# A change to a kernel

A Trainium2 kernel in Tile for eight cores. Each change is traced through the code before it is run; then its result is given, and at the end why.

## The inputs

From the reference program:

~~~python
D_MODEL = 1024
BATCH = 1
SEQ = 512
DEPTH = 1
GRID_W = 64
CTX_LEN = 256
N_FOURIER_GROUPS = 4
FOURIER_GROUP = 128
D_FOURIER = N_FOURIER_GROUPS * FOURIER_GROUP
D_RNN = D_MODEL
N_RNN_HEADS = 8
RNN_HEAD = D_RNN // N_RNN_HEADS
CONV_W = 4
CONV_LEFT = 2
LRU_C = 8.0
N_DIRS = 2
COL_F = D_FOURIER
COL_X = COL_F + D_RNN
COL_G = COL_X + D_RNN
COL_A = COL_G + D_MODEL
D_IN = COL_A + D_MODEL
N_EXPERTS = 16
CAPACITY_FACTOR = 2
D_EXPERT = 1536
N_MOD = 6
EPS = 1e-6
POS_MAX_PERIOD = 10000.0
kernel_name = 'hybrid_fourier_rglru_ec_moe_dit'
_drawn_inputs = setup_float32
def setup_float32(seed: int = 0) -> dict:
    key = jax.random.key(0)
    ks = jax.random.split(key, 24)
    f32 = jnp.float32
    def nrm(k, shape, fan_in):
        return jax.random.normal(k, shape, f32) * (fan_in ** -0.5)
    u = jax.random.uniform(ks[10], (DEPTH, N_DIRS, D_RNN), f32, 0.9, 0.999)
    s = u ** (1.0 / LRU_C)
    lru_lambda = jnp.log(s) - jnp.log1p(-s)
    return {
        'x': jax.random.normal(ks[0], (BATCH, SEQ, D_MODEL), f32),
        'c': jax.random.normal(ks[1], (BATCH, D_MODEL), f32),
        'ctx': jax.random.normal(ks[2], (BATCH, CTX_LEN, D_MODEL), f32),
        'c_ctx': jax.random.normal(ks[3], (D_MODEL,), f32),
        'w_ada': nrm(ks[4], (DEPTH, D_MODEL, N_MOD * D_MODEL), D_MODEL),
        'b_ada': 0.01 * jax.random.normal(ks[5], (DEPTH, N_MOD * D_MODEL), f32),
        'norm1_g': 1.0 + 0.02 * jax.random.normal(ks[6], (DEPTH, D_MODEL), f32),
        'norm2_g': 1.0 + 0.02 * jax.random.normal(ks[7], (DEPTH, D_MODEL), f32),
        'w_in': nrm(ks[8], (DEPTH, D_MODEL, D_IN), D_MODEL),
        'w_four': nrm(ks[9], (DEPTH, D_FOURIER, D_MODEL), D_FOURIER),
        'conv_w': nrm(ks[11], (DEPTH, CONV_W, D_RNN), CONV_W),
        'conv_b': 0.01 * jax.random.normal(ks[12], (DEPTH, D_RNN), f32),
        'lru_lambda': lru_lambda,
        'lru_wa': nrm(ks[13], (DEPTH, N_DIRS, N_RNN_HEADS, RNN_HEAD, RNN_HEAD), RNN_HEAD),
        'lru_ba': 0.01 * jax.random.normal(ks[14], (DEPTH, N_DIRS, D_RNN), f32),
        'lru_wi': nrm(ks[15], (DEPTH, N_DIRS, N_RNN_HEADS, RNN_HEAD, RNN_HEAD), RNN_HEAD),
        'lru_bi': 0.01 * jax.random.normal(ks[16], (DEPTH, N_DIRS, D_RNN), f32),
        'w_lru': nrm(ks[17], (DEPTH, D_RNN, D_MODEL), D_RNN),
        'w_out': nrm(ks[18], (DEPTH, D_MODEL, D_MODEL), D_MODEL),
        'w_router': nrm(ks[19], (DEPTH, D_MODEL, N_EXPERTS), D_MODEL),
        'w_gate_e': nrm(ks[20], (DEPTH, N_EXPERTS, D_MODEL, D_EXPERT), D_MODEL),
        'w_up_e': nrm(ks[21], (DEPTH, N_EXPERTS, D_MODEL, D_EXPERT), D_MODEL),
        'w_down_e': nrm(ks[22], (DEPTH, N_EXPERTS, D_EXPERT, D_MODEL), D_EXPERT),
        'final_g': 1.0 + 0.02 * jax.random.normal(ks[23], (D_MODEL,), f32),
    }
def setup_float32(seed=0):
    import zlib
    import numpy as np
    out = dict(_drawn_inputs(seed))
    spreads = {}
    factors = {'norm2_g': 5.38, 'conv_b': 3.648, 'lru_ba': 8.0, 'lru_bi': 8.0, 'final_g': 2.96}
    for name, (base, spread) in spreads.items():
        noise = np.random.default_rng([zlib.crc32(name.encode()), seed]).standard_normal(out[name].shape)
        drawn = base * np.exp(spread * noise) if base else spread * noise
        out[name] = __import__('jax').numpy.asarray(drawn.astype(out[name].dtype))
    for name, factor in factors.items():
        out[name] = (out[name] * factor).astype(out[name].dtype)
    return out
def setup_inputs():
    return {k: jnp.asarray(v).astype(jnp.bfloat16) for k, v in setup_float32(0).items()}
~~~

## The kernel

This version passes the check below. Parts that the changes do not touch are left out, as marked.

~~~python
import math
import numpy as np
import ml_dtypes
from concourse import mybir
import concourse.bass as bass
F32 = mybir.dt.float32
F32R = mybir.dt.float32r
BF = mybir.dt.bfloat16
F16 = mybir.dt.float16
ALU = mybir.AluOpType
AF = mybir.ActivationFunctionType
AX = mybir.AxisListType
G8 = [list(range(8))]
R8 = ("core_a", "core_b", "hbm")
# ... lines 15 to 21 stand in the diff
    "wz_x": 126976, "ctx_sb": 90112, "mask": 194560, "wai": 113664, "wz_f": 187392, "wz_g": 195584, "dtf": 159744, "wz_gf": 185344, "wz_gr": 130048,
    "posrs": 211776, "poscs": 211520, "wr": 211264, "w_or": 179200, "w_four": 112640, "w_lru": 157696, "w_oc": 145408, "cols": 147968, "mhalf": 212352,
    "mod1": 72960, "AA": 129696, "wzr_x": 86016, "sq": 77824, "cjunk": 70656, "cssq": 115712, "h": 0, "BB": 72704, "bhl": 212256, "wzr_f": 119808, "zp0":
    191488, "zp1": 205824, "idf": 209952, "dg": 203776, "wzr_g": 136192, "war": 201728, "dft_c": 132096, "wzr_gf": 108544, "wzr_gr": 140288, "cst":
    210976, "dft_t": 69632, "dgc": 114688, "hc": 169984, "rsl": 183296, "wg00": 95232, "wg01": 163840, "wg02": 151552, "wg03": 101376, "wg04": 148480,
    "wg05": 133120, "wg06": 123904, "wg07": 116736, "zb": 212192, "zt": 77824, "sA": 212416, "hba": 212448, "xs": 144384, "ztf": 77824, "ur": 198656,
    "wu00": 160768, "wu01": 166912, "wu02": 113664, "wu03": 154624, "wu04": 89088, "wu05": 169984, "fz": 80896, "thr0": 206880, "a0": 86016, "om0": 61440,
    "thr1": 82944, "a1": 191488, "om1": 77824, "ztg": 187392, "ti0": 92160, "ti1": 173056, "am2": 64512, "h0": 201728, "gcs": 136192, "ge": 35840, "h1":
    32768, "fmy": 40960, "wu06": 176128, "wu07": 126976, "wd00": 65536, "wd01": 119808, "wd02": 81920, "wd03": 77824, "wd04": 61440, "wd05": 72704,
    "wg10": 130048, "wg11": 136192, "wg12": 139264, "q": 37888, "qh": 39936, "ql": 15360, "hzb": 41472, "zt_gf": 6144, "th_gf": 4096, "zt_gr": 8192,
    "th_gr": 0, "worT": 2048, "xsl": 10240, "mod2": 193792, "g1h": 34368, "A2": 194048, "awr": 32768, "gwr": 33280, "gwrb": 14848, "tmpb": 33792, "tmpc":
    14336, "awrs": 34304, "slc": 34400, "dd": 6144, "y": 12288, "bcb": 76800, "wos": 8192, "wg13": 142336, "wg14": 98304, "wg15": 92160, "wg16": 86016,
    "wg17": 107520, "wu10": 69632, "wu11": 110592, "wu12": 104448, "lx": 27648, "y2": 24576, "yb": 26624, "vv": 28224, "bwr": 28160, "lp": 27904, "junk":
    193536, "sqp": 12288, "lg": 25600, "x2b": 24576, "x2f": 183296, "rs2": 194080, "mx": 26112, "sc": 25856, "sm": 26144, "so": 194144, "wu13": 57344,
    "wu14": 54272, "wu15": 157696, "wu16": 145408, "wu17": 51200, "cmp": 36864, "rsum": 194112, "rk": 194176, "pg": 60416, "xg": 179200, "xgt": 189440,
    "wd10": 8192, "wd11": 45056, "wd12": 24576, "wd13": 30720, "sg00": 196608, "hid": 173056, "sob": 194208, "p01": 190464, "sg01": 195584, "pct": 36864,
    "gs": 38912, "pcta": 0, "oa": 14336, "sq3a": 193920, "x3a0": 191488, "x3a1": 181248, "x3a2": 185344, "x3a3": 187392, "sg02": 37888, "oT": 16384,
    "sg10": 18432, "sg11": 19456, "sg12": 20480, "os_": 18432, "x3": 8192, "sq3": 11264, "x3g": 10240, "rs3": 11296, "of": 16384}
def input_shard_spec():
    return {
        "c": (None, R8),
        "c_ctx": (R8,),
        "w_ada": (None, R8, None),
        "w_four": (None, None, R8),
        "conv_w": (None, None, R8),
        "conv_b": (None, R8),
        "lru_lambda": (None, None, R8),
# ... lines 49 to 52 left out
        "w_lru": (None, None, R8),
# ... lines 54 to 61 left out
def _tables():
# ... lines 63 to 81 left out
    a1 = 2 * np.pi * ((i[:, None] * i[None]) % 128) / 128
    dft_c = np.concatenate([np.cos(a1), np.sin(a1)], 1) / np.sqrt(128)
# ... lines 84 to 89 left out
def kernel(tc, ins, outs):
    nc = tc.nc
    V, S, P, T, D = nc.vector, nc.scalar, nc.gpsimd, nc.tensor, nc.sync
    out = outs[0]
    pid = nc.partition_id()
    tabs = {k: nc.inline_tensor(v, name="tab_" + k) for k, v in _tables().items()}
# ... lines 96 to 98 left out
    with tc.sbuf_pool(name="pp", bufs=1) as pool, tc.psum_pool(name="ps", bufs=1) as psp, tc.manual_schedule():
        def sb(name, shape, dt=F32):
            if REC is not None:
                return REC(name, shape, dt, pool.tile(shape, dt, name=name, offset=0))
            return pool.tile(shape, dt, name=name, offset=OFFS[name])
        def ps(name, bank, shape=(128, 512), dt=F32):
            return psp.tile(list(shape), dt, name=name, offset=2048 * bank)
        def dma(eng, o, i):
            return eng.dma_start(out=o, in_=i)
        def bc(ap, shape):
            return ap.to_broadcast(shape)
        crow = sb("crow", [128, 2], BF)
        w_ada = sb("w_ada", [128, 6144], BF)
        dma(D, w_ada[:, 0:2048], ins["w_ada"][0][:, 0:2048])
        S.dma_start(out=crow[:, 0:1], in_=ins["c"].rearrange("o (p a) -> (o p) a", a=1), allow_slow_non_contiguous=True)
        S.dma_start(out=crow[:, 1:2], in_=ins["c_ctx"].rearrange("(p a) -> p a", a=1), allow_slow_non_contiguous=True)
        S.preload_act_table_set("natural_log_exp_and_others")
        rows = sb("rows", [128, 128], BF)
        P.memset(rows[:], 0.0)
        lamc = sb("lamc", [128, 2], BF)
        identb_t = sb("identb", [128, 128], BF)
        identb = lambda: identb_t[:]
        dma(D, identb_t[:], tabs["identb"][:, :])
        x_sb = sb("x_sb", [128, 4, 1024], BF)
# ... lines 123 to 132 stand in the diff
        dma(D, pkh[:], tabs["pkh"][:, :])
        D.dma_start(out=lamc[:], in_=ins["lru_lambda"][0].rearrange("d p -> p d"), allow_slow_non_contiguous=True)
        dma(P, rows[48:56, :], ins["norm1_g"].rearrange("o (a b) -> (o a) b", b=128))
        dma(P, rows[0:48, :], ins["b_ada"].rearrange("o (a b) -> (o a) b", b=128))
        dma(P, rows[72:76, :], ins["conv_w"][0])
        dma(P, rows[76:77, :], ins["conv_b"][:, :])
        dma(P, rows[79:81, :], ins["lru_ba"][0])
        dma(P, rows[81:83, :], ins["lru_bi"][0])
        dma(P, rows[56:64, :], ins["norm2_g"].rearrange("o (a b) -> (o a) b", b=128))
        dma(P, rows[64:72, :], ins["final_g"].rearrange("(a b) -> a b", b=128))
        ones = sb("ones", [128, 128], BF)
        V.memset(ones[:], 1.0)
        epst = sb("epst", [128, 1])
        V.memset(epst[:], 1e-6)
        onef = sb("onef", [128, 128])
        V.memset(onef[:], 1.0)
        wsrc = sb("wsrc", [128, 512], BF)
        V.memset(wsrc[:], 0.0)
        def warm(n, bank=7, cols=512):
            j = ps("warm", bank)
            for _ in range(n):
                T.matmul(j[:, 0:cols], ones[:], wsrc[:, 0:cols], start=True, stop=True)
        def gate_pe(ap, n, bank):
            j = ps("warm", bank)
            T.matmul(j[0:ap.shape[1], 0:4], ap, ap[:, 0:4], start=True, stop=True)
            warm(n, bank)
        AGP = "R p f -> S p R f"
        ag1 = sb("ag1", [128, 8, 32])
        ag2 = sb("ag2", [128, 8, 32])
        fall = sb("fall", [128, 8, 256], F16)
        qha = sb("qha", [128, 8, 512], BF)
# ... lines 164 to 172 stand in the diff
            cc.remote_dma_broadcast_einops(dst, src, remote_sem=sem, repeat=pat, **kw)
        def recv(dst, sem):
            cc.wait_inc(sem, 16, acquire=[dst])
        warm(9)
        cs = sb("cs", [128, 2])
        ce = sb("ce", [128, 2])
        V.tensor_copy(cs[:], crow[:])
        V.tensor_scalar(ce[:], cs[:], -1.0, 80.0, ALU.mult, ALU.min)
        S.activation(ce[:], ce[:], AF.Exp)
        spa = sb("spa", [128, 2])
        spb = sb("spb", [128, 2])
        sA = sb("sA", [128, 2])
        hba = sb("hba", [128, 4])
        V.tensor_scalar(ce[:], ce[:], 1.0, None, ALU.add)
        V.reciprocal(ce[:], ce[:])
        V.tensor_tensor(cs[:], cs[:], ce[:], ALU.mult)
# ... lines 189 to 198 stand in the diff
        am1 = sb("am1", [128, 16, 2])
        V.tensor_reduce(am1[:].rearrange("p a b -> p (a b)"), ap1[:].rearrange("p j (n h) -> p (j n) h", h=2), AX.X, ALU.add)
        send(ag1[:], am1[:].rearrange("p a b -> p (a b)"), sm1)
# ... lines 202 to 207 stand in the diff
        w_in = ins["w_in"][0].rearrange("(k p) c -> p k c", p=128)
        wz = {}
        offs = {"x": pid * 128 + 512, "f": (pid // 2) * 128, "g": pid * 128 + 1536, "gf": pid * 128 + 2560, "gr": pid * 128 + 3584}
        def load_wz(nm):
            wz[nm] = sb("wz_" + nm, [128, 8, 128], BF)
            return dma(D, wz[nm][:], w_in[:, :, bass.ds(offs[nm], 128)])
        lx_i = load_wz("x")
        if True:
            tc.add_manual_dep(lx_i.ins, pkb_i.ins.name, mybir.DependencyInfo(mybir.DependencyClass.Sync, mybir.DependencyReason.DATA), reason="after the ada exchange")
        ctx_sb = sb("ctx_sb", [128, 2, 1024], BF)
        for i in range(2):
            dma(D, ctx_sb[:, i], ins["ctx"][0][128 * i:128 * (i + 1), :])
        idf = sb("idf", [128, 128])
        cst = sb("cst", [128, 68])
        identf = lambda: idf[:]
        mask = sb("mask", [128, 512], BF)
        P.memset(mask[:, 128:512], 1.0)
        wai = sb("wai", [128, 4, 128], BF)
# ... lines 226 to 230 left out
        dtf = sb("dtf", [128, 2, 256], F16)
# ... lines 232 to 235 left out
        posrs = sb("posrs", [16, 128], BF)
        poscs = sb("poscs", [128, 128], BF)
        dma(D, posrs[:], tabs["posrf"][:, bass.ds(pid * 128, 128)])
        dma(D, poscs[:], tabs["poscf"][:, bass.ds(pid * 128, 128)])
        wr = sb("wr", [128, 8, 16], BF)
        dma(D, wr[:], ins["w_router"][0].rearrange("(k p) e -> p k e", p=128))
        w_or = sb("w_or", [128, 1024], BF)
        dma(D, w_or[:], ins["w_out"][0][bass.ds(pid * 128, 128), :])
        w_four = sb("w_four", [128, 4, 128], BF)
        dma(D, w_four[:], ins["w_four"][0].rearrange("(k p) e -> p k e", p=128))
        w_lru = sb("w_lru", [128, 8, 128], BF)
        dma(D, w_lru[:], ins["w_lru"][0].rearrange("(p k) e -> p k e", p=128))
        w_oc = sb("w_oc", [128, 8, 128], BF)
        dma(D, w_oc[:], ins["w_out"][0].rearrange("(k p) e -> p k e", p=128)[:, :, bass.ds(pid * 128, 128)])
        wts, wq = {}, []
        for e in range(2):
            for nm in ("g", "u", "d"):
# ... lines 253 to 259 stand in the diff
                    t = sb(f"w{nm}{e}{k}", [128, 12, 256], BF)
                    src = ins["w_down_e"][0, e].rearrange("(f p) d -> p f d", p=128)[:, :, 256 * k:256 * (k + 1)]
                    m, n = 12, 3
                elif nm == "d":
                    t = sb(f"w{nm}{e}{k}", [128, 2, 1024], BF)
                    src = ins["w_down_e"][0, e, 256 * k:256 * (k + 1), :].rearrange("(k p) d -> p k d", p=128)
                    m, n = 2, 2
                else:
                    t = sb(f"w{nm}{e}{k}", [128, 1536], BF)
                    src = ins["w_gate_e" if nm == "g" else "w_up_e"][0, e, 128 * k:128 * (k + 1), :]
                    m, n = 1536, 2
# ... lines 271 to 278 stand in the diff
            p = ps(f"xt{k}", k % 4)
            pt, st = (pk16[:, 0:512], pk16[:, 512:1024]) if k < 4 else (pkb[:, 0:512], pkb[:, 512:1024])
            kk = k % 4
            T.matmul(p[:], pt[:, 128 * kk:128 * (kk + 1)], st, start=True, stop=False)
            for i in range(4):
                T.matmul(p[:, 128 * i:128 * (i + 1)], x_sb[:, i, 128 * k:128 * (k + 1)], identb(), start=False, stop=(i == 3))
                if i < 3:
                    warm(fill[i])
# ... lines 287 to 294 left out
        warm(3, cols=256)
        xts = [xt(0, (2, 3, 3)), xt(1)]
        rt_ps = ps("rt_ps", 5, (128, 128))
        T.matmul(rt_ps[:], rows[:], identb(), start=True, stop=True)
        xts += [xt(2), xt(3)]
        warm(2)
        cols = sb("cols", [128, 128])
        V.tensor_copy(cols[:], rt_ps[:])
        cjunk = sb("cjunk", [128, 1024], BF)
        cssq = sb("cssq", [128, 2])
# ... lines 305 to 310 stand in the diff
        AA = sb("AA", [128, 2, 8])
        BB = sb("BB", [128, 2, 8])
        for n in range(2):
            V.scalar_tensor_tensor(AA[:, n], mod1[:, 8:16, n], 1.0, cols[:, 8:16], ALU.add, ALU.add)
            V.tensor_tensor(AA[:, n], AA[:, n], cols[:, 48:56], ALU.mult)
        h = sb("h", [128, 8, 512], F32R)
        hc = sb("hc", [128, 8, 256], F32R)
        sq = sb("sq", [128, 8, 512], BF)
# ... lines 319 to 321 left out
        rsl = sb("rsl", [128, 512])
        zp0 = sb("zp0", [128, 516], F32R)
        zp1 = sb("zp1", [128, 260], F32R)
        dg = sb("dg", [128, 4, 128], F32R)
        war = sb("war", [128, 4, 128], F32R)
        dft_c = sb("dft_c", [128, 256], F32R)
        dft_t = sb("dft_t", [128, 8, 256], F32R)
# ... lines 329 to 345 left out
        for k in range(8):
# ... lines 347 to 350 left out
            if k == 1:
                bhl = sb("bhl", [128, 8, 2, 2], BF)
# ... lines 353 to 356 left out
            if k == 2:
# ... lines 358 to 360 left out
                P.tensor_scalar(zp0[:, 0:2], onef[:, 0:2], 0.0, None, ALU.mult)
                P.tensor_scalar(zp0[:, 514:516], onef[:, 0:2], 0.0, None, ALU.mult)
                P.tensor_scalar(zp1[:, 0:2], onef[:, 0:2], 0.0, None, ALU.mult)
                P.tensor_scalar(zp1[:, 258:260], onef[:, 0:2], 0.0, None, ALU.mult)
                P.tensor_copy(idf[:], pkh[:, 0:128])
                for kd in range(4):
                    P.tensor_scalar(dg[:, kd], identf(), cols[:, 72 + kd:73 + kd], None, ALU.mult)
                P.tensor_copy(wzr["g"][:], wz["g"][:])
                P.tensor_copy(war[:], wai[:])
                P.tensor_copy(dft_c[:], pkf[:])
                P.tensor_copy(wzr["gf"][:], wz["gf"][:])
# ... lines 372 to 389 stand in the diff
                    V.scalar_tensor_tensor(dgc[:, i, 1], identb(), cssq[:, i:i + 1], dgc[:, i, 0], ALU.mult, ALU.subtract)
            if k >= 4:
                square(k)
            zmm1(zx[:], "x", k, h)
            T.matmul(ssq[:], ones[:], sq[:, k], start=(k == 0), stop=(k == 7))
# ... lines 395 to 398 left out
        for k in range(8):
            src = cts[k // 2][:, 256 * (k % 2):256 * (k % 2) + 256]
            if k == 5:
                S.activation(hc[:, k], src, AF.Copy, scale=AA[:, 1, k:k + 1])
            else:
                V.tensor_scalar(hc[:, k], src, AA[:, 1, k:k + 1], None, ALU.mult)
            zmm1(zxc[:], "x", k, hc)
            if k == 5:
# ... lines 407 to 412 stand in the diff
            t = zbp[nms[0]] = ps("zb_ps" + nms[0], bank, (128, len(nms), 4))
            for c, nm in enumerate(nms):
                for k in range(8):
                    T.matmul(t[:, c], wz[nm][:, k], bhl[:, k].rearrange("p a b -> p (a b)"), start=(k == 0), stop=(k == 7))
        def zbred(ci, nm, n=1):
            V.tensor_reduce(zb[:, ci:ci + n], zbp[nm][:].rearrange("p c (n h) -> p c n h", h=2), AX.X, ALU.add)
# ... lines 419 to 425 stand in the diff
        zmm(z_f, "f", range(4))
        z_g = ps("z_g", 4)
        zbred(0, "x")
        zt = sb("zt", [128, 512])
        V.tensor_tensor(zt[:, 0:512], zx[:], rsl[:], ALU.mult)
        S.activation(zp1[:, 2:258], zxc[:], AF.Identity, bias=zb[:, 0, 1:2])
        S.activation(zp0[:, 2:514], zt[:, 0:512], AF.Identity, bias=zb[:, 0, 0:1])
        zbred(1, "f", 2)
        V.tensor_scalar(spb[:], spb[:], 0.0, None, ALU.max)
# ... lines 435 to 440 stand in the diff
            T.matmul(cv[:, 512:1024], dg[:, k], zp0[:, k:k + 512], start=(k == 0), stop=(k == 3))
        for k in range(4):
            T.matmul(cv[:, 256:512], dg[:, k], zp1[:, k:k + 256], start=(k == 0), stop=(k == 3))
        zmm(z_f, "f", range(4, 8))
        ztf = sb("ztf", [128, 512])
        V.tensor_tensor(ztf[:], z_f[:], rsl[:], ALU.mult)
        ur = sb("ur", [128, 768], F32R)
        S.activation(ur[:], cv[:, 256:1024], AF.Identity, bias=cols[:, 76:77])
# ... lines 449 to 454 stand in the diff
            T.matmul(p[:, 512:1024], war[:, w], ur[:, 256:768], start=True, stop=True)
            T.matmul(p[:, 256:512], war[:, w], ur[:, 0:256], start=True, stop=True)
            gp[nm] = p
        a_, om, ti = {}, {}, {}
        for d in range(2):
# ... lines 460 to 462 left out
            S.activation(t[:], gp[f"r{d}"][:, 256:1024], AF.Tanh, bias=hba[:, d:d + 1], scale=0.5)
            S.activation(a_[d][:], t[:], AF.Exp, bias=sA[:, d:d + 1], scale=sA[:, d:d + 1])
            P.tensor_tensor(om[d][:], a_[d][:], a_[d][:], ALU.mult)
# ... lines 466 to 471 left out
        ztg = sb("ztg", [128, 512])
# ... lines 473 to 480 left out
        gcs = sb("gcs", [128, 4, 256], F32R)
# ... lines 482 to 489 left out
        am2 = sb("am2", [128, 32])
# ... lines 491 to 499 left out
        h0 = sb("h0", [128, 768])
        h1 = sb("h1", [128, 768])
# ... lines 502 to 504 left out
        ge = sb("ge", [128, 512])
# ... lines 506 to 514 left out
        fmy = sb("fmy", [128, 256], F16)
# ... lines 516 to 520 left out
        qh = sb("qh", [128, 512], BF)
        ql = sb("ql", [128, 512], BF)
# ... lines 523 to 531 left out
        hzb = sb("hzb", [128, 2])
        zbred(3, "gf", 2)
        V.tensor_scalar(hzb[:], zb[:, 3:5, 0], 0.5, None, ALU.mult)
        zt_, th = {}, {}
        for i, (nm, p) in enumerate((("gf", z_gf), ("gr", z_gr))):
            zt_[nm] = sb("zt_" + nm, [128, 512])
            V.tensor_tensor(zt_[nm][:], p[:], rsl[:], ALU.mult)
            th[nm] = sb("th_" + nm, [128, 512])
            S.activation(th[nm][:], zt_[nm][:], AF.Tanh, bias=hzb[:, i:i + 1], scale=0.5)
        worT = sb("worT", [128, 8, 128], BF)
        for j in range(2):
            p = ps(f"wo{j}", 2 - j, (128, 4, 128))
            for i in range(4):
# ... lines 545 to 551 stand in the diff
            T.matmul(xsl_ps[:, 128 * i:128 * (i + 1)], xs[:, i], identb(), start=False, stop=(i == 3))
        xsl = sb("xsl", [128, 512])
        S.activation(xsl[:], xsl_ps[:], AF.Copy)
        yf = ps("yf", 5)
        for k in range(4):
            T.matmul(yf[:], w_four[:, k], fall[:, 2 * k:2 * k + 2].rearrange("p a b -> p (a b)"), start=(k == 0), stop=(k == 3))
        y = sb("y", [128, 512])
        mod2 = sb("mod2", [128, 32])
        V.tensor_reduce(mod2[:], ag2[:].rearrange("p r f -> p f r"), AX.X, ALU.add)
        V.tensor_tensor(mod2[:], mod2[:], cols[:, 16:48], ALU.add)
        g1h = sb("g1h", [128, 8])
        V.tensor_scalar(g1h[:], mod2[:, 0:8], 0.5, None, ALU.mult)
        A2 = sb("A2", [128, 8])
        V.scalar_tensor_tensor(A2[:], mod2[:, 16:24], 1.0, cols[:, 56:64], ALU.add, ALU.mult)
        awr = sb("awr", [128, 8, 16])
        gwr = sb("gwr", [128, 8, 16])
        gwrb = sb("gwrb", [128, 8, 32], BF)
        tmpb = sb("tmpb", [128, 8, 16])
        tmpc = sb("tmpc", [128, 8, 32], BF)
# ... lines 571 to 573 left out
        V.tensor_copy(gwrb[:, :, 0:16], gwr[:])
        V.tensor_tensor(gwrb[:, :, 16:32], gwr[:], gwrb[:, :, 0:16], ALU.subtract)
        V.tensor_tensor(tmpb[:], wr[:], ex(mod2[:, 8:16]), ALU.mult)
        V.tensor_copy(tmpc[:, :, 0:16], tmpb[:])
        V.tensor_tensor(tmpc[:, :, 16:32], tmpb[:], tmpc[:, :, 0:16], ALU.subtract)
        awrs = sb("awrs", [128, 16])
        V.tensor_copy(awrs[:], awr[:, bass.ds(pid, 1), :].rearrange("p a b -> p (a b)"))
        slc = sb("slc", [128, 2])
        V.tensor_copy(slc[:, 0:1], g1h[:, bass.ds(pid, 1)])
        V.tensor_copy(slc[:, 1:2], cols[:, bass.ds(pid + 64, 1)])
        dd = sb("dd", [128, 2, 128])
# ... lines 585 to 590 stand in the diff
        bc_ps = ps("bc_ps", 2, (128, 2, 128))
        for i in range(2):
            T.matmul(bc_ps[:, i], onef[:], dd[:, i], start=True, stop=True)
        bcb = sb("bcb", [128, 2, 128])
        V.tensor_copy(bcb[:], bc_ps[:])
        wos = sb("wos", [128, 8, 128], BF)
        V.tensor_tensor(wos[:], w_oc[:], bcb[:, 0:1].to_broadcast([128, 8, 128]), ALU.mult)
        wload(8)
        for k in range(8):
            T.matmul(yr[:], w_lru[:, k], qla[:, k], start=False, stop=(k == 7))
# ... lines 601 to 609 left out
        lx = sb("lx", [128, 4, 16])
        S.activation(lx[:], lx_ps[:], AF.Copy)
        warm(6, bank=0)
        y2 = sb("y2", [128, 512])
        yb = sb("yb", [128, 512], BF)
# ... lines 615 to 619 left out
        vv = sb("vv", [128, 16])
        V.tensor_reduce(vv[:], v_ps[:].rearrange("p (h e) -> p e h", h=2), AX.X, ALU.add)
        bwr = sb("bwr", [128, 16])
# ... lines 623 to 626 left out
        lp = sb("lp", [128, 4, 16])
# ... lines 628 to 630 left out
        recv(la[:], smp)
        x2p = [ps(f"x2p{i}", 4 + i, (128, 128)) for i in range(4)]
        sqp = sb("sqp", [128, 4])
        junk = sb("junk", [128, 128], BF)
        for i in range(4):
            T.matmul(x2p[i][:], xsl[:, 128 * i:128 * (i + 1)], identf(), start=True, stop=False)
        warm(2, bank=1)
        for i in range(4):
            for k in range(8):
                T.matmul(x2p[i][:], ya[:, k, 128 * i:128 * (i + 1)], wos[:, k], start=False, stop=(k == 7))
            S.activation(junk[:], x2p[i][:], AF.Square, accum_out=sqp[:, i:i + 1])
# ... lines 642 to 676 stand in the diff
            V.tensor_tensor(so[:], sc[:, :, bass.ds(pid * 2, 2)], sm[:].rearrange("p (a o) -> p a o", o=1).to_broadcast([128, 4, 2]), ALU.mult)
            rsb = []
            for e in range(2):
                sp_ = ps(f"sp{e}", (0, 7)[e])
                for i in range(4):
                    T.matmul(sp_[:, 128 * i:128 * (i + 1)], so[:, i, e:e + 1].to_broadcast([128, 128]), identf(), start=True, stop=True)
                rsb.append(sp_)
                if e == 0:
# ... lines 685 to 691 stand in the diff
        pg = sb("pg", [128, 2, 4, 64], BF)
# ... lines 693 to 699 stand in the diff
            V.tensor_tensor(rsum[:, e], cst[:, 64:68], rsum[:, e], ALU.subtract)
        def place(e):
            rk_ps = ps(f"rk_ps{e}", 2 + e, (128, 4))
            for i in range(4):
# ... lines 704 to 726 stand in the diff
        def ffn_in(e, b):
            pgu = []
            for nm in ("g", "u"):
                p = ps(f"p{nm}{e}{b}", 4 + nb[0] % 4, (128, 4, 64))
                nb[0] += 1
                for f in range(4):
                    fo = 128 * (4 * b + f)
                    for k in range(8):
                        T.matmul(p[:, f], wts[e, nm, k][:, fo:fo + 128], xg[:, e, k], start=(k == 0), stop=(k == 7))
# ... lines 736 to 739 left out
        def ffn_out(e):
            wd = lambda f, dk: wts[e, "d", dk // 2][:, f, 128 * (dk % 2):128 * (dk % 2) + 128] if e else wts[e, "d", f // 2][:, f % 2, 128 * dk:128 * (dk + 1)]
            for h, (a, b) in enumerate(((0, 4), (4, 6)) if e else ((0, 4), (4, 8))):
                po = ps(f"po{e}{h}", h, (128, b - a, 64))
                for dk in range(a, b):
                    for f in range(12):
                        T.matmul(po[:, dk - a], wd(f, dk), hid[:, e, f], start=(f == 0), stop=(f == 11))
                V.tensor_tensor(oT[:, a:b, 64 * e:64 * e + 64], po[:], mod2[:, 24 + a:24 + b].rearrange("p (a o) -> p a o", o=1).to_broadcast([128, b - a, 64]), ALU.mult)
                if e and h:
                    os_out(0)
            if e:
                pl = {dk: ps(f"po1_{dk}", dk - 2, (128, 64)) for dk in (6, 7)}
                for f0, f1 in ((0, 8), (8, 12)):
# ... lines 753 to 761 stand in the diff
            a, b = ((0, 4), (4, 6), (6, 8))[j]
# ... lines 763 to 776 stand in the diff
        V.tensor_copy(sob[:], so[:])
        for e in range(2):
            V.tensor_tensor(p01[:, :, 64 * e:64 * e + 64], cst[:, 0:64].rearrange("p (o a) -> p o a", o=1).to_broadcast([128, 4, 64]), rk[:, e].rearrange("p (a o) -> p a o", o=1).to_broadcast([128, 4, 64]), ALU.is_equal)
        ffn_in(0, 1)
        gather(1)
        pct_ps = ps("pct_ps", 2)
        for i in range(4):
            T.matmul(pct_ps[:, 128 * i:128 * (i + 1)], p01[:, i], identb(), start=True, stop=True)
        gs_ps = ps("gs_ps", 3, (128, 2))
        for i in range(4):
            T.matmul(gs_ps[:], p01[:, i], sob[:, i], start=(i == 0), stop=(i == 3))
        pct = sb("pct", [128, 512], BF)
        S.activation(pct[:], pct_ps[:], AF.Copy)
        gs = sb("gs", [128, 1])
        for e in range(2):
            V.tensor_copy(gs[64 * e:64 * e + 64, :], gs_ps[64 * e:64 * e + 64, e:e + 1])
        pcta = sb("pcta", [128, 8, 512], BF)
        oa = sb("oa", [128, 8, 128], BF)
        sq3a = sb("sq3a", [128, 8, 4])
        x3a = [sb(f"x3a{i}", [128, 8, 128], BF) for i in range(4)]
        cctx = tc.collective(replica_groups=G8, shared_outs=[t[:] for t in (pcta, oa, sq3a, *x3a)], sems=7)
        cc = cctx.__enter__()
        smc, smo, sms3, *smx3 = cc.sems
# ... lines 800 to 808 left out
        cc.remote_dma_broadcast_einops(oa[:], os_[:].rearrange("p a b -> p (a b)"), remote_sem=smo, rearrange="R p (S f) -> S p R f")
# ... lines 810 to 812 left out
        warm(8, bank=0)
        x3 = sb("x3", [128, 4, 128])
        x3g = sb("x3g", [128, 4, 128], BF)
        sq3 = sb("sq3", [128, 4])
        py = [ps(f"py{i}", 4 + i, (128, 128)) for i in range(4)]
# ... lines 818 to 825 left out
        rs3 = sb("rs3", [128, 4])
# ... lines 827 to 837 left out
        of = sb("of", [128, 4, 1024], BF)
# ... lines 839 to 844 left out
~~~

## The check

Each version is built for the chip and then run in the instruction-level simulator with its race detector on. The run must end, and the outputs must be finite and agree with the reference within bounds. A version can fail by a data race, a semaphore race, a deadlock, NaN or inf, wrong values, a read of memory that it has not written, or a refusal by the build. The simulator fills memory that was never written with NaN and refuses most reads of bytes that still belong to an earlier tile. Tile gives a tile its slot at its first write; tiles of one tag take their slots in the order in which the code first writes them, while other ready work may be reordered; a deadlock over slots is found when the kernel is built. The race detector takes semaphore waits and drains, with what follows from them, as order. Queue order serves between TensorE's matmuls and transposes, except in the row-tile case below; on another engine it does not order a compute instruction's write after an earlier compute instruction's read, whatever the distance. It also counts as data races, when nothing orders them, two engines on one PSUM bank and 32-partition quadrant, reads included; two matmuls from different row tiles of one tiling mode into one bank and quadrant; and two Pool instructions in which different Q7 cores both read or both write the same 16 partitions, the cores being counted from each operand's start partition. A wait on an engine's compute instruction covers its earlier compute instructions. Most reads of SBUF or PSUM bytes last written under another tensor's name are refused, padding included.

## Change 1, to the kernel above

~~~diff
--- before.py
+++ after.py
@@ -15,7 +15,6 @@
 DUMP = None
 REC = None
 WARM1 = 3
-PACE = 5
 OFFS = {"w_ada": 32768, "crow": 0, "rows": 72704, "identb": 210464, "x_sb": 61440, "pk16": 98304, "pkb": 181248, "pkf": 94208, "pkh": 129024, "lamc":
     32, "ones": 210720, "epst": 212160, "onef": 147456, "wsrc": 197632, "ag1": 69632, "ag2": 100352, "fall": 104448, "qha": 24576, "qla": 53248, "ya":
     45056, "la": 189440, "sqa": 212032, "x2a": 16384, "cs": 64, "ce": 96, "chl": 212384, "spb": 129792, "spa": 129760, "am1": 73088, "gate": 212320,
@@ -123,10 +122,12 @@
         pk16 = sb("pk16", [16, 1024], BF)
         pkb = sb("pkb", [128, 1024], BF)
         for i in range(4):
-            dma(D, x_sb[:, i], ins["x"][0][128 * i:128 * (i + 1), :])
+            xd = dma(D, x_sb[:, i], ins["x"][0][128 * i:128 * (i + 1), :])
+            if i == 2:
+                pkb_i = xd
             if i == 0:
                 dma(D, pk16[:], tabs["pk16"][:, :])
-        pkb_i = dma(D, pkb[:, 0:512], tabs["pkb"][:, :])
+        dma(D, pkb[:, 0:512], tabs["pkb"][:, :])
         pkf = sb("pkf", [128, 256])
         dma(D, pkf[:], tabs["pkf"][:, :])
         pkh = sb("pkh", [128, 324], F16)
@@ -164,9 +165,9 @@
         qla = sb("qla", [128, 8, 512], BF)
         ya = sb("ya", [128, 8, 512], BF)
         la = sb("la", [128, 8, 64])
-        sqa = sb("sqa", [128, 8, 4])
+        sqa = sb("sqa", [128, 9, 4])
         x2a = sb("x2a", [128, 8, 512], BF)
-        cctx = tc.collective(replica_groups=G8, shared_outs=[t[:] for t in (ag1, ag2, fall, qha, qla, ya, la, sqa, x2a)], sems=9)
+        cctx = tc.collective(replica_groups=G8, shared_outs=[t[:] for t in (ag1, ag2, fall, qha, qla, ya, la)] + [sqa[:, 0:8], x2a[:]], sems=9)
         cc = cctx.__enter__()
         sm1, sm2, smf, smq, sml, smy, smp, sms, smx = cc.sems
         def send(dst, src, sem, pat=AGP, **kw):
@@ -189,10 +190,6 @@
         chl = sb("chl", [128, 2, 2], BF)
         V.tensor_copy(chl[:, :, 0], cs[:])
         V.tensor_tensor(chl[:, :, 1], cs[:], chl[:, :, 0], ALU.subtract)
-        V.tensor_scalar(spb[:], lamc[:], -1.0, None, ALU.mult)
-        V.tensor_tensor(spa[:], lamc[:], spb[:], ALU.min)
-        S.activation(spa[:], spa[:], AF.Exp)
-        S.activation(spa[:], spa[:], AF.Ln, bias=1.0)
         ap1 = ps("ap1", 5, (128, 16, 4))
         for j in range(16):
             T.matmul(ap1[:, j], w_ada[:, 128 * j:128 * (j + 1)], chl[:].rearrange("p a b -> p (a b)"), start=True, stop=True)
@@ -202,6 +199,10 @@
         for h in range(2):
             hs = slice(64 * h, 64 * h + 64)
             V.tensor_copy(pkb[hs, 512:1024].rearrange("p (a b) -> p a b", b=64), identb_t[hs, hs].rearrange("p (o b) -> p o b", o=1).to_broadcast([64, 8, 64]))
+        V.tensor_scalar(spb[:], lamc[:], -1.0, None, ALU.mult)
+        V.tensor_tensor(spa[:], lamc[:], spb[:], ALU.min)
+        S.activation(spa[:], spa[:], AF.Exp)
+        S.activation(spa[:], spa[:], AF.Ln, bias=1.0)
         gate = sb("gate", [128, 1])
         gate_i = P.memset(gate[:], 0.0)
         recv(ag1[:], sm1)
@@ -253,7 +254,7 @@
                 for k in range((6, 4)[e] if nm == "d" else 8):
                     wq.append((e, nm, k))
         wdma = []
-        def wload(n):
+        def wload(n, pace=4):
             for _ in range(min(n, len(wq))):
                 e, nm, k = wq.pop(0)
                 if nm == "d" and e == 1:
@@ -271,8 +272,8 @@
                 for h in range(n):
                     sl_ = slice(h * m // n, (h + 1) * m // n)
                     i = dma(D, t[:, sl_], src[:, sl_])
-                    if len(wdma) >= PACE:
-                        tc.add_manual_dep(i.ins, wdma[-PACE].ins.name, mybir.DependencyInfo(mybir.DependencyClass.Sync, mybir.DependencyReason.DATA), reason="pace")
+                    if len(wdma) >= pace:
+                        tc.add_manual_dep(i.ins, wdma[-pace].ins.name, mybir.DependencyInfo(mybir.DependencyClass.Sync, mybir.DependencyReason.DATA), reason="pace")
                     wdma.append(i)
                 wts[e, nm, k] = t
         def xt(k, fill=(0, 0, 0)):
@@ -305,6 +306,7 @@
         dgc = sb("dgc", [128, 2, 2, 128], BF)
         mhalf = sb("mhalf", [128, 4])
         V.memset(mhalf[:], -0.5)
+        V.memset(sqa[:, 8], 1024e-6)
         xs = sb("xs", [128, 4, 128], BF)
         mod1 = sb("mod1", [128, 16, 2])
         V.tensor_reduce(mod1[:].rearrange("p a b -> p (a b)"), ag1[:].rearrange("p r f -> p f r"), AX.X, ALU.add)
@@ -372,18 +374,6 @@
                 P.tensor_copy(wzr["gr"][:], wz["gr"][:])
                 P.tensor_copy(mask[:, 0:128], pkh[:, 128:256])
                 P.tensor_copy(cst[:], pkh[:, 256:324])
-                dq = dft_t[:].rearrange("p (c a) (t m) -> p c a t m", c=2, m=4)
-                bq = dtf[:].rearrange("p c (t m) -> p c t m", m=4)
-                P.tensor_copy(dft_t[:].rearrange("p (c a) t -> p c a t", c=2)[:, :, 0], dtf[:])
-                for a in (1, 2, 3):
-                    for m in range(4):
-                        turn = a * m % 4
-                        if turn % 2 == 0:
-                            P.tensor_scalar(dq[:, :, a, :, m], bq[:, :, :, m], (1.0, 0, -1.0)[turn], None, ALU.mult)
-                        else:
-                            sg_ = 1.0 if turn == 1 else -1.0
-                            P.tensor_scalar(dq[:, 0, a, :, m], bq[:, 1, :, m], sg_, None, ALU.mult)
-                            P.tensor_scalar(dq[:, 1, a, :, m], bq[:, 0, :, m], -sg_, None, ALU.mult)
             if k == 4:
                 for i in range(2):
                     V.tensor_scalar(dgc[:, i, 0], identb(), cssq[:, i:i + 1], None, ALU.mult)
@@ -407,6 +397,19 @@
                 S.activation(rsl[:], ssq[:], AF.Ln, bias=epst[:], scale=1.0 / 1024)
                 S.activation(rsl[:], rsl[:], AF.Exp, scale=-0.5)
                 S.preload_act_table(AF.Tanh)
+        dq = dft_t[:].rearrange("p (c a) (t m) -> p c a t m", c=2, m=4)
+        bq = dtf[:].rearrange("p c (t m) -> p c t m", m=4)
+        def turns(a):
+            if a == 0:
+                V.tensor_copy(dft_t[:].rearrange("p (c a) t -> p c a t", c=2)[:, :, 0], dtf[:])
+            for m in range(4 if a else 0):
+                turn = a * m % 4
+                if turn % 2 == 0:
+                    V.tensor_scalar(dq[:, :, a, :, m], bq[:, :, :, m], (1.0, 0, -1.0)[turn], None, ALU.mult)
+                else:
+                    sg_ = 1.0 if turn == 1 else -1.0
+                    V.tensor_scalar(dq[:, 0, a, :, m], bq[:, 1, :, m], sg_, None, ALU.mult)
+                    V.tensor_scalar(dq[:, 1, a, :, m], bq[:, 0, :, m], -sg_, None, ALU.mult)
         zb = sb("zb", [128, 5, 2])
         zbp = {}
         def zbias(nms, bank):
@@ -419,7 +422,7 @@
         def zmm(p, nm, ks=range(8)):
             for k in ks:
                 zmm1(p[:], nm, k, h)
-        wload(8)
+        wload(8, 6)
         zbias(("x",), 2)
         zbias(("f", "g"), 3)
         z_f = ps("z_f", 5)
@@ -435,6 +438,8 @@
         V.tensor_tensor(spa[:], spa[:], spb[:], ALU.add)
         V.tensor_scalar(sA[:], spa[:], -4.0, None, ALU.mult)
         V.tensor_scalar(hba[:], cols[:, 79:83], 0.5, None, ALU.mult)
+        turns(0)
+        turns(1)
         V.tensor_copy(xs[:], x_sb[:, :, bass.ds(pid * 128, 128)])
         cv = ps("cv", 0, (128, 1024))
         for k in range(4):
@@ -449,6 +454,8 @@
         wload(6)
         fz = sb("fz", [128, 512], F32R)
         V.tensor_scalar(fz[:], ztf[:], zb[:, 1, 0:1], None, ALU.add)
+        turns(2)
+        turns(3)
         gp = {}
         for nm, w, b in (("r0", 0, 2), ("r1", 2, 6), ("i0", 1, 0)):
             p = ps("g" + nm, b, (128, 1024))
@@ -545,7 +552,7 @@
                 k = 4 * j + i
                 T.matmul(p[:, i], w_or[:, 128 * k:128 * (k + 1)], identb(), start=True, stop=True)
             S.activation(worT[:, 4 * j:4 * j + 4], p[:], AF.Copy)
-        xsl_ps = ps("xsl_ps", 0)
+        xsl_ps = ps("xsl_ps", 3)
         T.matmul(xsl_ps[:], posrs[:], pk16[:, 512:1024], start=True, stop=False)
         T.matmul(xsl_ps[:], poscs[:], pkb[:, 512:1024], start=False, stop=False)
         for i in range(4):
@@ -585,6 +592,7 @@
         for i in range(2):
             V.tensor_scalar(dd[:, i], identf(), slc[:, i:i + 1], None, ALU.mult)
         V.scalar_tensor_tensor(y[:], th["gf"][:], 1.0, yf[:], ALU.add, ALU.mult)
+        warm(6, bank=2)
         yr = ps("yr", 1)
         for k in range(8):
             T.matmul(yr[:], w_lru[:, k], qha[:, k], start=(k == 0), stop=False)
@@ -642,35 +650,35 @@
         warm(8, bank=1)
         S.preload_act_table(AF.Exp)
         lg = sb("lg", [128, 4, 16])
-        V.tensor_reduce(lg[:].rearrange("p a b -> p (a b)"), la[:].rearrange("p r f -> p f r"), AX.X, ALU.add)
         x2f = sb("x2f", [128, 4, 128])
         x2b = sb("x2b", [128, 4, 128], BF)
         for i in range(4):
             V.tensor_copy(x2b[:, i], x2p[i][:])
+        V.tensor_reduce(lg[:].rearrange("p a b -> p (a b)"), la[:].rearrange("p r f -> p f r"), AX.X, ALU.add)
         for i in range(4):
             S.activation(x2f[:, i], x2p[i][:], AF.Copy)
         rs2 = sb("rs2", [128, 4])
         so = sb("so", [128, 4, 2])
-        send(sqa[:], sqp[:], sms)
+        send(sqa[:, 0:8], sqp[:], sms)
         send(x2a[:], x2b[:].rearrange("p a b -> p (a b)"), smx)
-        recv(sqa[:], sms)
+        recv(sqa[:, 0:8], sms)
         if True:
             V.tensor_reduce(rs2[:], sqa[:].rearrange("p r f -> p f r"), AX.X, ALU.add)
             gate_pe(rs2[:], 4, 3)
-            V.tensor_scalar(rs2[:], rs2[:], 1.0 / 1024, 1e-6, ALU.mult, ALU.add)
             P.tensor_tensor(rs2[:], rs2[:], mhalf[:], ALU.pow)
             ex4 = lambda ap: ap.rearrange("p (a o) -> p a o", o=1).to_broadcast([128, 4, 16])
-            V.tensor_tensor(lg[:], lg[:], ex4(rs2[:]), ALU.mult)
+            V.scalar_tensor_tensor(lg[:], lg[:], 32.0, ex4(rs2[:]), ALU.mult, ALU.mult)
             V.tensor_tensor(lg[:], lg[:], bwr[:].rearrange("p (o a) -> p o a", o=1).to_broadcast([128, 4, 16]), ALU.add)
             gate_pe(rs2[:], 3, 3)
             mx = sb("mx", [128, 4])
             V.tensor_reduce(mx[:], lg[:], AX.X, ALU.max)
-            gate_pe(mx[:], 3, 3)
+            gate_pe(mx[:], 2, 3)
             ex4 = lambda ap: ap.rearrange("p (a o) -> p a o", o=1).to_broadcast([128, 4, 16])
             V.tensor_tensor(lg[:], lg[:], ex4(mx[:]), ALU.subtract)
             sc = sb("sc", [128, 4, 16])
             S.activation(sc[:], lg[:], AF.Exp)
             S.preload_act_table(AF.Silu)
+            V.tensor_scalar(rs2[:], rs2[:], 32.0, None, ALU.mult)
             sm = sb("sm", [128, 4])
             V.tensor_reduce(sm[:], sc[:], AX.X, ALU.add)
             V.reciprocal(sm[:], sm[:])
@@ -685,7 +693,7 @@
                     warm(4, bank=3)
             recv(x2a[:], smx)
             cctx.__exit__(None, None, None)
-        wload(5)
+        wload(5, 6)
         cmp = sb("cmp", [128, 2, 4, 512], BF)
         rsum = sb("rsum", [128, 2, 4])
         rk = sb("rk", [128, 2, 4])
@@ -693,7 +701,6 @@
         p01 = sb("p01", [128, 4, 128], BF)
         sob = sb("sob", [128, 4, 2], BF)
         xg = sb("xg", [128, 2, 8, 64], BF)
-        xgt = sb("xgt", [128, 4, 64])
         def ranks(e):
             for j in range(4):
                 V.scalar_tensor_tensor(cmp[:, e, j, 128 * j:512], rsb[e][:, 128 * j:512], so[:, j, e:e + 1], mask[:, 0:512 - 128 * j], ALU.is_le, ALU.mult, accum_out=rsum[:, e, j:j + 1])
@@ -704,23 +711,21 @@
                 for j in range(i + 1):
                     T.matmul(rk_ps[:, i:i + 1], cmp[:, e, j, 128 * i:128 * (i + 1)], ones[:, 0:1], start=(j == 0), stop=(j == i))
             if e == 0:
-                warm(3, bank=1)
+                warm(2, bank=1)
             V.tensor_tensor(rk[:, e], rk_ps[:], rsum[:, e], ALU.add)
-            for i in range(4):
-                V.tensor_scalar(pg[:, e, i], cst[:, 0:64], rk[:, e, i:i + 1], rs2[:, i:i + 1], ALU.is_equal, ALU.mult)
+            for i in (3, 0, 1, 2):
+                (P if i == 3 else V).tensor_scalar(pg[:, e, i], cst[:, 0:64], rk[:, e, i:i + 1], rs2[:, i:i + 1], ALU.is_equal, ALU.mult)
         def gather(e):
-            for h in range(2):
-                p = ps(f"xg{e}{h}", h, (128, 4, 64))
-                for k in range(4 * h, 4 * h + 4):
+            for c in range(4):
+                p = ps(f"xg{e}{c}", c, (128, 2, 64))
+                for k in (2 * c, 2 * c + 1):
                     for i in range(4):
-                        T.matmul(p[:, k % 4], x2a[:, k, 128 * i:128 * (i + 1)], pg[:, e, i], start=(i == 0), stop=(i == 3))
-                if h:
-                    b4 = lambda ap: ap.rearrange("p (a o) -> p a o", o=1).to_broadcast([128, 4, 64])
-                    V.tensor_tensor(xgt[:], p[:], b4(A2[:, 4:8]), ALU.mult)
-                    V.tensor_tensor(xg[:, e, 4:8], xgt[:], b4(mod2[:, 12:16]), ALU.add)
-                else:
-                    for k in range(4):
-                        S.activation(xg[:, e, k], p[:, k], AF.Identity, scale=A2[:, k:k + 1], bias=mod2[:, 8 + k:9 + k])
+                        T.matmul(p[:, k % 2], x2a[:, k, 128 * i:128 * (i + 1)], pg[:, e, i], start=(i == 0), stop=(i == 3))
+                for k in (2 * c, 2 * c + 1):
+                    if c % 2:
+                        V.tensor_scalar(xg[:, e, k], p[:, k % 2], A2[:, k:k + 1], mod2[:, 8 + k:9 + k], ALU.mult, ALU.add)
+                    else:
+                        S.activation(xg[:, e, k], p[:, k % 2], AF.Identity, scale=A2[:, k:k + 1], bias=mod2[:, 8 + k:9 + k])
         hid = sb("hid", [128, 2, 12, 64], BF)
         oT = sb("oT", [128, 8, 128], BF)
         nb = [0]
@@ -753,9 +758,9 @@
                     for dk in (6, 7):
                         for f in range(f0, f1):
                             T.matmul(pl[dk][:], wd(f, dk), hid[:, 1, f], start=(f == 0), stop=(f == 11))
-                os_out(1)
                 S.activation(oT[:, 6, 64:128], pl[6][:], AF.Copy, scale=mod2[:, 30:31])
                 V.tensor_scalar(oT[:, 7, 64:128], pl[7][:], mod2[:, 31:32], None, ALU.mult)
+                os_out(1)
                 os_out(2)
         os_ = sb("os_", [128, 8, 128], BF)
         def os_out(j):
@@ -763,14 +768,14 @@
             p = ps(f"os_ps{j}", (2, 3, 1)[j], (128, b - a, 128))
             for i in range(a, b):
                 T.matmul(p[:, i - a], oT[:, i], identb(), start=True, stop=True)
-            if j:
+            if j == 2:
                 V.tensor_scalar(os_[:, a:b], p[:], gs[:], None, ALU.mult)
             else:
                 S.activation(os_[:, a:b], p[:], AF.Copy, scale=gs[:])
         ranks(0)
         place(0)
         gather(0)
-        wload(10)
+        wload(10, 6)
         ranks(1)
         ffn_in(0, 0)
         place(1)
~~~

### Trace

1. The hunks, in order.
 - `PACE` goes; `OFFS` keeps every entry, including `"sqa": 212032` and `"epst": 212160`.
 - `pkb_i` now names the x DMA of i = 2.
 - `sqa` goes from [128, 8, 4] to [128, 9, 4]; the collective shares `sqa[:, 0:8]`.
 - The `spa`/`spb` ops (two V, two S) move after the ada send.
 - `wload` takes `pace`, 4 by default and 6 in three calls.
 - `V.memset(sqa[:, 8], 1024e-6)` is new, after the `mhalf` memset.
 - The `dft_t` build moves from Pool to V, in `turns(0..3)`.
 - `xsl_ps` moves from bank 0 to bank 3; `warm(6, bank=2)` is added before `yr`.
 - The `lg` reduce moves behind the `x2b` copies; the send and receive use `sqa[:, 0:8]`; the reduce to `rs2` reads all 9 rows; factors of 32 are added.
 - `xgt` goes; `pg` row 3 goes to Pool; `gather` uses four banks, 0 to 3.
 - `os_out(1)` moves down and evacuates on S.

2. Pacing. `pkb_i = xd` is set at i == 2, so `lx_i` waits on an x load issued earlier on the same queue. With `pace=6` and `len(wdma)` = 6 the dependency is on `wdma[-6]`, the first transfer; at 5 there is none. Could an index run out or a cycle form? The guard `len(wdma) >= pace` keeps it legal and each edge points backwards.

3. `spa`/`spb`. `spb` is written by V from `lamc`, `spa` from both, then Exp and Ln. The next printed reader is `V.tensor_scalar(spb[:], spb[:], 0.0, ...)`, after the move, and the `spa` add follows it. The writers still come first under the same names.

4. `sqa` size. Rows are 4 fp32 = 16 bytes. The old tile is 8 × 16 = 128 bytes, 212032 to 212160. The new one is 9 × 16 = 144 bytes, 212032 to 212176. Which tile starts at 212160? `"epst": 212160`, a [128, 1] fp32 tile, so 212160 to 212164. Row 8 of `sqa` starts at 212032 + 128 = 212160. The two tiles share bytes on all partitions, and no `OFFS` entry moved to make room. `sb` passes `offset=OFFS[name]`, so these addresses are the ones used when `REC` is None, as printed.

5. Are the lifetimes disjoint? `V.memset(epst[:], 1e-6)` stands early, beside the `ones` memset. `V.memset(sqa[:, 8], 1024e-6)` stands after `mhalf`, before `mod1`. The printed reader is `S.activation(rsl[:], ssq[:], AF.Ln, bias=epst[:], scale=1.0 / 1024)`, in the second k loop at k == 5, later in the code. No printed line writes `epst` again. So the read of `epst` comes after its four bytes were last written under the name `sqa`. The check refuses exactly such a read.

6. Would the clobber show in the values otherwise? The bias would be 1.024e-3 in place of 1e-6, beside a mean square of order one, a shift far below bf16 rounding. The numbers would probably survive; the ownership of the bytes would not. Could the overlap appear as a slot deadlock instead? If the memset had to wait for the release of `epst`, it would wait for the Ln, which needs `ssq`, which needs V work queued after the memset: a cycle. With fixed offsets under `tc.manual_schedule()` the printed lines do not show such a wait, so the refusal of the read is the better reading, with the cycle second.

7. The `rs2` algebra. The reduce gives sum + 1024e-6 = 1024 (mean + 1e-6); power -0.5 gives 1/32 of the wanted value. `lg` takes 32.0, and `rs2` takes 32.0 before `pg` reads it. The arithmetic closes, and `mhalf` is -0.5 as before. Row 8 is outside the shared output, so no remote write touches it.

8. `turns`. `dft_t` covers 69632 to 77824 and formerly had its first write at k == 2; a later first write cannot newly collide with its predecessors. `dtf` covers 159744 to 160768 and is read longer now. `wu00` starts at 160768 and `w_lru` ends at 159744. `wu15` (157696 to 160768) is an e = 1 tile loaded much later. V reads fp16 in SBUF and writes float32r, legal operands. The matmuls that read `dft_t` are left out; all four turns precede the `gp` matmuls in the code.

9. PSUM banks. `xsl_ps` in bank 3 follows `gr0`, which spans banks 2 and 3 and is read by S (Tanh) earlier; the left-out lines may use bank 3 too, which cannot be judged. `warm(6, bank=2)` writes bank 2 after `wo0`, whose reader is the `worT` copy on S; `bc_ps` comes later in that bank. These are different tiles on one bank: Tile makes the later tile's first write wait until the earlier tile has had its last use, which orders such engine pairs.

10. `gather`. For c = 0, bank 0 is read by S; c = 1, bank 1 by V; c = 2, bank 2 by S; c = 3, bank 3 by V. k runs 0,1 / 2,3 / 4,5 / 6,7. Within a bank each start clears the written-bits of the whole bank, yet k = 0 has finished its four matmuls before k = 1 begins, so nothing still accumulates. The Trainium skill states that the clear touches bits and not data, so the first column block stays. `rk_ps0` in bank 2 is read by V before `pg` exists, and the `xg02` matmuls need `pg`. Every `xg[:, e, k]` for k 0 to 7 is written.

11. `pg` on Pool for i = 3 reads `cst`, `rk` and `rs2`, all SBUF, so the ban on PSUM for that engine is met. `os_out(1)` reads `oT` 4 to 6, complete before the new place; rows 6 and 7 are read only by `os_out(2)`.

12. Weighing. The certain fault on every schedule that keeps V's order is `sqa` row 8 lying on `epst` at 212160 while `epst` still has a reader. It is met at the `rsl` Ln, early in the kernel, before any other changed place of concern. The forecast is a refused read of bytes that now hold another tile's data; a build deadlock over the overlap is the weaker alternative.

Verdict before the run: it reads memory that it has not written, or goes out of bounds (chance of passing: 6 in 100).

### Result

The version deadlocked.

~~~text
concourse.bass_interp.DeadlockException: Deadlock detected!
Tile sqa_157 (needed by I-160, InstRemoteDMABroadcastHostgenTriggerAnt from kernel.py::171) is waiting for a slot of tag 'offset=212032 bytes=160 bufs=1 align_bytes=32' of pool 'pp' (bufs=1); live tiles on the bytes of that tag's free slots: epst_144.
If tiles on the same bytes must be live at the same time, give one of them other bytes, for example with offset= or a larger ring window.
Core 0, ins I-161, InstRegisterAlu from kernel.py::171 deadlocked waiting for instruction I-160, InstRemoteDMABroadcastHostgenTriggerAnt from kernel.py::171 to start in instruction I-161
Core 0, ins I-206, InstRemoteDMABroadcastHostgenTriggerAnt from kernel.py::174 deadlocked waiting for instruction I-160, InstRemoteDMABroadcastHostgenTriggerAnt from kernel.py::171 to complete in instruction I-206
Core 0, ins I-206, InstRemoteDMABroadcastHostgenTriggerAnt from kernel.py::174 deadlocked waiting for instruction I-161, InstRegisterAlu from kernel.py::171 to start in instruction I-206
Core 0, ins I-214, InstMemset from kernel.py::207 deadlocked waiting for instruction I-206, InstRemoteDMABroadcastHostgenTriggerAnt from kernel.py::174 to start in instruction I-214
Core 0, ins I-215, InstRemoteWaitInc from kernel.py::176 deadlocked waiting for instruction I-206, InstRemoteDMABroadcastHostgenTriggerAnt from kernel.py::174 to complete in instruction I-215
Core 0, ins I-215, InstRemoteWaitInc from kernel.py::176 deadlocked waiting for instruction I-214, InstMemset from kernel.py::207 to start in instruction I-215
Core 0, ins I-215, InstRemoteWaitInc from kernel.py::176 deadlocked waiting for instruction I-160, InstRemoteDMABroadcastHostgenTriggerAnt from kernel.py::171 to start in instruction I-215
Core 0, ins I-224, InstMemset from kernel.py::225 deadlocked waiting for instruction I-215, InstRemoteWaitInc from kernel.py::176 to start in instruction I-224
[cut]
~~~

## Trying a fix

Step 4 found the shared bytes and step 6 the wait as its weaker form. The message names `sqa_157` in the slot at 212032, 160 padded bytes, and live `epst_144` at 212160; I-160 cannot start. A repair has to clear 212160 to 212192. The `mhalf` slot has 16 unused padding bytes.

~~~diff
--- before.py
+++ after.py
@@ -144,5 +144,6 @@
         ones = sb("ones", [128, 128], BF)
         V.memset(ones[:], 1.0)
-        epst = sb("epst", [128, 1])
+        mhe = sb("mhalf", [128, 5])
+        epst = mhe[:, 4:5]
         V.memset(epst[:], 1e-6)
         onef = sb("onef", [128, 128])
@@ -305,5 +306,5 @@
         cssq = sb("cssq", [128, 2])
         dgc = sb("dgc", [128, 2, 2, 128], BF)
-        mhalf = sb("mhalf", [128, 4])
+        mhalf = mhe[:, 0:4]
         V.memset(mhalf[:], -0.5)
         V.memset(sqa[:, 8], 1024e-6)
~~~

No tile then starts at 212160, and `sqa` ends with its padding at 212192, where `zb` starts. The joint tile takes 20 bytes, still inside 212352 to 212384, below `chl`, so no total grows. Its two parts are written in disjoint columns before their reads. The small new risk is slicing an access pattern again with `[:]`; the larger one is a fault in `turns`, `gather` or bank 3 that the build deadlock hid. Chance of passing: 80 in 100.

The patched version passed the check.

The run confirms that, with `epst` off the bytes of `sqa`, the build ends and the check passes; the patched version was not run on a chip. The patch cures the fault for the check and keeps every line of change 1. "A repair has to clear 212160 to 212192" is too strict: moving `sqa` to free bytes would do too. The joint tile only holds the `mhalf` slot from the `epst` memset on. No later fault showed behind the deadlock.

## Why change 1 failed

A tile waits for live tiles on its bytes; the check's slot rule and the message give this. The old eight rows ended exactly at 212160, so exact adjacency protected the passing kernel.

`V.memset(epst[:], 1e-6)` gives `epst` its slot early. Its last printed reader is the Ln with `bias=epst[:]`, far later. Between them the collective, whose `shared_outs` include `sqa[:, 0:8]`, needs the slot of `sqa` and waits for the release of `epst`. The first send waits behind it.

On S the Ln stands behind `S.activation(hc[:, k], src, AF.Copy, scale=AA[:, 1, k:k + 1])`. `AA` comes from `mod1`, whose reduce reads `ag1` and so comes after the marker of `recv(ag1[:], sm1)`, I-215, which by the message waits for this core's own blocked send I-206 and for I-160. So `epst` is never released. The message's list is cut before the Ln; this last link is read from the printed code.

On a chip. The build stops while the instructions are being ordered, so no program exists and nothing reaches a chip.

The trace in hindsight. Step 4 found the right pair, but steps 5 and 6 chose the wrong consequence. Step 5 assumed that `V.memset(sqa[:, 8], 1024e-6)` simply overwrites `epst`. Step 6 raised a cycle, then set it aside because "the printed lines do not show such a wait". The stated check already said that Tile gives a slot at first write and that a deadlock over slots is found at build. A fixed offset chooses the bytes; it does not cancel the wait for a live tile.

No step asked where `sqa` is first needed. That is at the collective, through `shared_outs`, well before the memset; step 6 placed the wait too late.

The 144 bytes to 212176 in step 4 are right for the data; the slot that Tile reserves is padded and ends at 212192, the start of `zb`. Step 12, following steps 5 and 6, wrongly ranked the refused read first and placed the failure at the Ln. The patched version showed no second fault.

To carry over. When a tile at a fixed offset grows, compare its padded end with the next tile's offset. If the two lifetimes overlap, find the first instruction that needs the later of the two tiles, collective entry included, and ask whether the last use of the earlier one waits for it, through data or through its engine's queue: if so, that is a slot deadlock at build.
